# Transformer layer with latent and sliding-window attention, gates and gated FFN

A Trainium2 kernel in raw Bass, and a series of changes to it. Each change is traced through the code, then its result is given.

The weights stream through numbered slots: the sync engine loads `raw`, the scalar engine writes the high part `whi`, the vector engine writes the remainder `wlo`, and the tensor engine multiplies with both. The semaphores `w_raw`, `w_hi`, `w_lo` and `w_used` count these steps, and `after_slot` splits the slot two ahead of the one just used. The phases are input projection, gates, transposes and latent projections, attention blocks, gated branch mix, output projection, gate-up and down projection. Matmul results lie in the eight banks of `ps`, and semaphores such as `bank_empty`, `g_sig`, `b_prod`, `u_silu` and `u_prod` count the reads that free them. The gpsimd engine prepares constants, applies the rotary embedding and copies the new keys behind the cached ones.

## The inputs

The reference program's inputs, by name, type and shape:

~~~text
x_prompt: float32 [1, 512, 1024]
x_sample: float32 [8, 16, 1024]
cache_mla_ckv: float32 [1, 8, 128, 256]
cache_mla_kpe: float32 [1, 8, 128, 32]
cache_swa_k: float32 [1, 8, 128, 2, 64]
cache_swa_v: float32 [1, 8, 128, 2, 64]
g_pre_mix: float32 [1, 1024]
w_in: float32 [1, 1024, 3488]
g_q: float32 [1, 384]
w_uq: float32 [1, 384, 768]
g_kv: float32 [1, 256]
w_ukv: float32 [1, 256, 8, 128]
swa_sinks: float32 [1, 8]
w_branch: float32 [1, 2, 512, 1024]
w_out: float32 [1, 1024, 1024]
g_post_mix: float32 [1, 1024]
g_pre_ffn: float32 [1, 1024]
w_gate_up: float32 [1, 1024, 5632]
w_down: float32 [1, 2816, 1024]
g_post_ffn: float32 [1, 1024]
~~~

## The kernel

This version passes the check below. Parts that the changes do not touch are left out, as marked.

~~~python
from contextlib import ExitStack
import numpy as np
import concourse.bass as bass
from concourse import mybir
F32 = mybir.dt.float32
F32R = mybir.dt.float32r
BF16 = mybir.dt.bfloat16
ALU = mybir.AluOpType
ACT = mybir.ActivationFunctionType
AX_X = mybir.AxisListType.X
P = 128
D = 1024
SEQ = 512
STREAMS = 8
FRAMES = 16
PAST = 128
CHUNK = 64
TOK = SEQ + STREAMS * FRAMES
TILES = TOK // P
HALF = TOK // 2
KD = D // P
HEADS = 8
NOPE, ROPE, VDIM = 64, 32, 64
QK = NOPE + ROPE
QL, KVL = 384, 256
HD = 64
KV_HEADS = 2
MIX_COLS = 1440
IN_CHUNK = 480
DFF = 2816
KF = DFF // P
EPS = 1e-6
MLA_SCALE = QK ** -0.5
SWA_SCALE = HD ** -0.5
KEYS = PAST + FRAMES
C_KV, C_PE, C_QS, C_KS, C_VS = QL, QL + KVL, QL + KVL + ROPE, 1184, 1312
IN0, G0, G1, BR0, WO0, GU0, DN0 = 0, 12, 20, 28, 36, 44, 88
SLOTS = DN0 + KF
JOBS = (
# ... lines 40 to 46 left out
def job_engine(kind, n):
    if kind == "qlat":
        return "both"
    if kind == "ckv":
        return "dve"
    if kind == "qs":
        return "act"
    return "act" if n % 2 else "dve"
def job_counts():
    act = dve = 0
    out = []
    for kind, n in JOBS:
        who = job_engine(kind, n)
        act += who != "dve"
        dve += who != "act"
        out.append((act, dve))
    return out
JOB_COUNTS = job_counts()
BLOCKS = (
# ... lines 66 to 70 left out
def groups():
    ids, g = [], -1
    last = None
    for kind, a, _, _ in BLOCKS:
        key = (kind, 0 if kind == "swa_s" else a)
        if key != last:
            g += 1
            last = key
        ids.append(g)
    return ids
GROUP = groups()
NB = len(BLOCKS)
FIRST_OF = [n == 0 or GROUP[n - 1] != GROUP[n] for n in range(NB)]
LAST_OF = [n == NB - 1 or GROUP[n + 1] != GROUP[n] for n in range(NB)]
GROUP_KIND = {GROUP[n]: BLOCKS[n][0] for n in range(NB)}
NGROUPS = GROUP[-1] + 1
def lo_groups(upto):
    return sum(GROUP_KIND[g] != "mla_s" for g in range(upto))
def window(c):
    base = max(0, (c // 2 - 1)) * P
    return base, max(0, c - 2) * CHUNK - base, (c + 1) * CHUNK - base
def n_keys(block):
    kind, a, b, _ = block
    if kind == "swa_p":
        return window(a)[2]
    if kind == "mla_p":
        return (b + 1) * P
    return KEYS
def rope_tables():
    half = HD // 2
    inv = np.float32(10000.0) ** (-np.arange(half, dtype=np.float32) / np.float32(half))
    pos = np.concatenate([np.arange(SEQ), PAST + np.arange(STREAMS * FRAMES) % FRAMES]).astype(np.float32)
    ang = (pos[:, None] * inv[None, :].astype(np.float32)).astype(np.float32)
    shape = lambda a: np.ascontiguousarray(
        a.astype(np.float32).reshape(TILES, P, half).transpose(1, 0, 2).reshape(P, TILES * half))
    return shape(np.cos(ang)), shape(np.sin(ang))
def build_layer(nc, x_prompt, x_sample, cache_mla_ckv, cache_mla_kpe, cache_swa_k, cache_swa_v,
# ... lines 108 to 113 left out
    gates_dram = nc.dram_tensor("gates_scratch", (16, P, TOK), F32, kind="Internal").ap()
    x1_dram = nc.dram_tensor("x1_scratch", (P, TILES, D), F32, kind="Internal").ap()
# ... lines 116 to 120 left out
    def x_rows(t):
        return x_prompt[0, t * P:(t + 1) * P, :] if t < 4 else x_sample.rearrange("b t d -> (b t) d")
    def y_rows(t):
        return y_prompt[0, t * P:(t + 1) * P, :] if t < 4 else y_sample.rearrange("b t d -> (b t) d")
    SB0 = 16512
    def at(name, shape, word, dt=F32):
        return nc.alloc_sbuf_tensor_at(name, shape, dt, offset=SB0 + 4 * word)
# ... lines 128 to 155 left out
    def area(name, shape, word, dt=F32):
        return at(name, shape, 9600 + word, dt)
# ... lines 158 to 230 left out
    with ExitStack() as ctx:
        ps = ctx.enter_context(nc.psum_tensor("ps", [P, 8, 512], F32))
        def sem(name):
            return ctx.enter_context(nc.semaphore(name))
        x_in = [sem(f"x_in{t}") for t in range(TILES)]
        gpre_in, tab_in, wuq_in, wukv_in, sink_in = (sem(n) for n in ("gpre_in", "tab_in", "wuq_in", "wukv_in", "sink_in"))
        w_raw = [sem(f"w_raw{r}") for r in range(4)]
        w_hi, w_lo, w_used = sem("w_hi"), sem("w_lo"), sem("w_used")
        const_rdy, sink_rdy = sem("const_rdy"), sem("sink_rdy")
        h_ssq, h_sd, h_rs, h_norm, h_tr, h_hi_rdy = (sem(n) for n in ("h_ssq", "h_sd", "h_rs", "h_norm", "h_tr", "h_hi_rdy"))
# ... lines 241 to 243 left out
        pool_step, z_rdy, z_st, v_s_rdy = sem("pool_step"), sem("z_rdy"), sem("z_st"), sem("v_s_rdy")
        wuq_rdy, q_rdy, tails_rdy = sem("wuq_rdy"), sem("q_rdy"), sem("tails_rdy")
        g_sig = sem("g_sig")
        g_st = [sem("g_st0"), sem("g_st1")]
        job_full, job_act, job_dve = sem("job_full"), sem("job_act"), sem("job_dve")
        kpe_rdy = sem("kpe_rdy")
# ... lines 250 to 254 left out
        g_ld = [sem("g_ld0"), sem("g_ld1")]
        b_prod, b_sum, b_hi, b_lo = sem("b_prod"), sem("b_sum"), sem("b_hi"), sem("b_lo")
        wo_in, wo_mm = sem("wo_in"), sem("wo_mm")
        m_ssq, m_tot, m_sd, m_rs, m_sc, x1_rdy, x1_st = (
# ... lines 259 to 261 left out
        gpo_in, x1_in = sem("gpo_in"), sem("x1_in")
        u_silu, u_prod, u_hi, u_lo = sem("u_silu"), sem("u_prod"), sem("u_hi"), sem("u_lo")
        f_mm, f_ssq, f_tot, f_sd, f_rs, f_sc, y_rdy, y_st = (
            sem(n) for n in ("f_mm", "f_ssq", "f_tot", "f_sd", "f_rs", "f_sc", "y_rdy", "y_st"))
        block = ctx.enter_context(nc.Block())
        def job_emptied(eng, j):
            who = job_engine(*JOBS[j])
            act, dve = JOB_COUNTS[j]
            if who == "act":
                eng.wait_ge(job_act, act)
            else:
                eng.wait_ge(job_dve, dve)
        def job_index(kind, n):
            return JOBS.index((kind, n))
        def rope_out(eng, base, x1v, x2v, cosv, sinv, ta, tb, tc, td, outs):
            eng.tensor_tensor(ta, x1v, cosv, ALU.mult).then_inc(pool_step, 1)
            eng.tensor_tensor(tb, x2v, sinv, ALU.mult).then_inc(pool_step, 1)
            eng.tensor_tensor(tc, x2v, cosv, ALU.mult).then_inc(pool_step, 1)
            eng.tensor_tensor(td, x1v, sinv, ALU.mult).then_inc(pool_step, 1)
            eng.wait_ge(pool_step, base + 4)
            for part, x1o, x2o in outs:
                eng.tensor_tensor(x1o, part(ta), part(tb), ALU.subtract).then_inc(pool_step, 1)
                eng.tensor_tensor(x2o, part(tc), part(td), ALU.add).then_inc(pool_step, 1)
            eng.wait_ge(pool_step, base + 4 + 2 * len(outs))
            return base + 4 + 2 * len(outs)
        def job_copies(kind, n, bank):
            if kind == "ckv":
# ... lines 289 to 332 left out
        def _(sp):
            def load(r, src, width):
                dst = raw[:, r, 0:8 * 128] if width == 128 else raw[:, r, 0:2 * width]
                sp.dma_start(dst.rearrange("p (k n) -> p k n", n=width), src).then_inc(w_raw[r], 16)
# ... lines 337 to 347 left out
            with sp.Fori(0, 3) as it:
                for j in range(4):
                    sp.wait_ge(w_lo, it * 4 + (G0 + j + 1))
                    load(j, win_v[:, :, bass.ds(it * 512 + (MIX_COLS + (4 + j) * P), P)], P)
                    sp.wait_ge(g_sig, it * 4 + (j + 1))
                    sp.dma_start(gates_dram[bass.ds(it * 4 + j, 1)].rearrange("a p n -> (a p) n"),
                                 gate_s[:, j % 2, :]).then_inc(g_st[j % 2], 16)
            sp.wait_ge(job_full, JOBS1)
            sp.dma_start(c_ckv[:], cache_mla_ckv[0].rearrange("b s c -> s b c")).then_inc(cache_in, 16)
# ... lines 357 to 359 left out
            for j in range(4):
                sp.wait_ge(w_lo, G1 + 4 + j + 1)
                load(j, wbr_v[:, :, j * P:(j + 1) * P], P)
                sp.wait_ge(g_sig, 12 + j + 1)
                sp.dma_start(gates_dram[12 + j], gate_s[:, j % 2, :]).then_inc(g_st[j % 2], 16)
            sp.wait_ge(z_st, 16 * 24)
            sp.wait_ge(w_used, BR0)
            sp.dma_start(ckv_new[:], s_ckv[0].rearrange("b t c -> t b c")).then_inc(new_in, 16)
            sp.dma_start(v_new[:], s_v[0, :, PAST - FRAMES:PAST].rearrange("b t g d -> t b (g d)")).then_inc(new_in, 16)
            sp.wait_ge(pv_done, NB)
            sp.wait_ge(g_st[0], 16 * 8)
            sp.wait_ge(g_st[1], 16 * 8)
            gates_v = gates_dram.rearrange("(b m) p n -> m p b n", b=2)
            for m in range(2):
                sp.dma_start(gate_r[:, m], gates_v[m]).then_inc(g_ld[m], 16)
            for m in range(8):
# ... lines 376 to 380 left out
                if m < 6:
                    sp.wait_ge(b_prod, 2 * (m + 1))
                    sp.dma_start(gate_r[:, m % 2], gates_v[m + 2]).then_inc(g_ld[m % 2], 16)
            sp.wait_ge(w_used, WO0)
            sp.wait_ge(b_lo, 8)
            for t in range(TILES):
# ... lines 387 to 406 left out
            for u in range(KF - 4):
                if u == 1:
                    sp.wait_ge(w_used, DN0)
                    sp.wait_ge(x1_st, 16 * TILES)
                    sp.dma_start(x1_r[:], x1_dram).then_inc(x1_in, 16)
# ... lines 412 to 416 left out
                sp.dma_start(y_rows(t), f_t[:, t, :]).then_inc(y_st, 16)
            sp.wait_ge(y_st, 16 * TILES)
        @block.gpsimd
        def _(pool):
            pool.memset(ident[:], 0.0).then_inc(pool_step, 1)
            pool.memset(mask_q[:], 0.0).then_inc(pool_step, 1)
            pool.memset(mask_k[:], 0.0).then_inc(pool_step, 1)
            pool.memset(raw[:, :, 960:1024], 0.0).then_inc(pool_step, 1)
            pool.memset(eps_c[:], EPS).then_inc(pool_step, 1)
            pool.wait_ge(pool_step, 5)
            pool.memset(mask_q[:, 0:CHUNK], 1.0).then_inc(const_rdy, 1)
            pool.memset(mask_k[:, CHUNK:P], -1e30).then_inc(const_rdy, 1)
            pool.affine_select(out=ident[:], in_=ident[:], compare_op=ALU.not_equal, fill=1.0, base=0,
                               pattern=[[-1, P]], channel_multiplier=1).then_inc(const_rdy, 1)
            pool.wait_ge(wuq_in, 16)
            pool.tensor_copy(wuq_hi[:], wuq_raw[:]).then_inc(pool_step, 1)
            pool.wait_ge(pool_step, 6)
            pool.tensor_tensor(wuq_lo[:], wuq_raw[:], wuq_hi[:].bitcast(F32), ALU.subtract).then_inc(wuq_rdy, 1)
            pool.wait_ge(wuq_rdy, 1)
            pool.wait_ge(sink_in, 16 * 9)
            for u in range(2):
                pool.tensor_copy(sink_c[64 * u:64 * u + 64, 0:4], sink_b[64 * u:64 * u + 64, u:8:2]).then_inc(pool_step, 1)
            pool.wait_ge(pool_step, 8)
            pool.tensor_scalar(nsink_c[:, 0:5], sink_c[:, 0:5], -1.0, None, ALU.mult).then_inc(sink_rdy, 1)
            pool.wait_ge(bank_empty, 25)
            pool.wait_ge(tab_in, 16 * 4)
            pool.tensor_copy(v_s[:], z[:, :, C_VS:MIX_COLS]).then_inc(v_s_rdy, 1)
            qk = z[:, :, C_QS:C_VS].rearrange("p t (h d) -> p t h d", d=HD)
            pairs = z[:, :, C_QS:C_KS].rearrange("p t (i g d) -> p t i g d", i=4, g=2)
            qk_outs = [(lambda v, g=g: v[:, :, 4 * g:4 * g + 4, :], pairs[:, :, :, g, 0:32], pairs[:, :, :, g, 32:64])
                       for g in range(2)]
            qk_outs.append((lambda v: v[:, :, 8:10, :], qk[:, :, 8:10, 0:32], qk[:, :, 8:10, 32:64]))
            cos_b = cos_t[:].unsqueeze(2).to_broadcast([P, TILES, 10, 32])
            sin_b = sin_t[:].unsqueeze(2).to_broadcast([P, TILES, 10, 32])
            n = rope_out(pool, 8, qk[:, :, :, 0:32], qk[:, :, :, 32:64], cos_b, sin_b,
                         rope_a[:], rope_b[:], rope_c[:], rope_d[:], qk_outs)
            pe_v = z[:, :, C_PE:C_QS]
            n = rope_out(pool, n, pe_v[:, :, 0:16], pe_v[:, :, 16:32], cos_t[:, :, 0:32:2], sin_t[:, :, 0:32:2],
                         rope_a[:, :, 0, 0:16], rope_b[:, :, 0, 0:16], rope_c[:, :, 0, 0:16], rope_d[:, :, 0, 0:16],
                         [(lambda v: v, pe_v[:, :, 0:16], pe_v[:, :, 16:32])])
            pool.wait_ge(z_rs, 2)
            for i, (lo, width, g_b) in enumerate(((0, QL, gq_b), (QL, KVL, gkv_b))):
                part = z[:, :, lo:lo + width]
# ... lines 460 to 467 left out
            def out(dst, src):
                pool.dma_start(dst, src).then_inc(z_st, 16)
# ... lines 470 to 475 left out
            for b in range(STREAMS):
                rows = slice(b * FRAMES, (b + 1) * FRAMES)
                out(s_k[0, b, PAST - FRAMES:PAST].rearrange("s g d -> s (g d)"), z[rows, 4, C_KS:C_VS])
                out(s_v[0, b, PAST - FRAMES:PAST].rearrange("s g d -> s (g d)"), z[rows, 4, C_VS:MIX_COLS])
            out(s_k[0, :, 0:PAST - FRAMES], cache_swa_k[0, :, FRAMES:PAST])
            out(s_v[0, :, 0:PAST - FRAMES], cache_swa_v[0, :, FRAMES:PAST])
            job_emptied(pool, JOBS1 - 1)
            job_emptied(pool, JOBS1 - 2)
            cos_q = cos_t[:, :, 0:32:2].unsqueeze(2).to_broadcast([P, TILES, HEADS, 16])
            sin_q = sin_t[:, :, 0:32:2].unsqueeze(2).to_broadcast([P, TILES, HEADS, 16])
            n = rope_out(pool, n, q_t[:, :, :, NOPE:NOPE + 16], q_t[:, :, :, NOPE + 16:QK], cos_q, sin_q,
                         qro_a[:], qro_b[:], qro_c[:], qro_d[:],
                         [(lambda v: v, q_t[:, :, :, NOPE:NOPE + 16], q_t[:, :, :, NOPE + 16:QK])])
            pool.tensor_copy(eps_c[:, 1:2], eps_c[:, 0:1]).then_inc(q_rdy, 1)
            for ct in range(2):
                pool.tensor_copy(ckv_Ta[:, ct, :, PAST:KEYS],
                                 ckv_T[:, ct, SEQ:TOK].rearrange("p (b t) -> p b t", t=FRAMES)).then_inc(tails_rdy, 1)
            pool.tensor_copy(k_Ta[:, :, PAST:KEYS], ks_T[:, SEQ:TOK].rearrange("p (b t) -> p b t", t=FRAMES)).then_inc(tails_rdy, 1)
            pool.wait_ge(tails_rdy, 3)
            pool.tensor_copy(kpe_Ta[64:96, :, PAST:KEYS],
                             kpe_T[64:96, SEQ:TOK].rearrange("p (b t) -> p b t", t=FRAMES)).then_inc(tails_rdy, 1)
            pool.wait_ge(z_st, 16 * 24)
        @block.scalar
        def _(act):
            act.dma_start(gpre_b[:], g_pre_mix.to_broadcast([P, D])).then_inc(gpre_in, 16)
            act.dma_start(wuq_raw[:], w_uq[0].rearrange("(k p) n -> p k n", p=P)).then_inc(wuq_in, 16)
            act.dma_start(cos_t[:], cos_dram.rearrange("p (t c) -> p t c", t=TILES)).then_inc(tab_in, 16)
            act.dma_start(sin_t[:], sin_dram.rearrange("p (t c) -> p t c", t=TILES)).then_inc(tab_in, 16)
            act.dma_start(gq_b[:], g_q.to_broadcast([P, QL])).then_inc(tab_in, 16)
            act.dma_start(gkv_b[:], g_kv.to_broadcast([P, KVL])).then_inc(tab_in, 16)
            for k in range(2):
                act.dma_start(w_uk[:, k], w_ukv[0, k * P:(k + 1) * P, :, 0:NOPE]).then_inc(wukv_in, 16)
                act.dma_start(w_uv[:, k], w_ukv[0, k * P:(k + 1) * P, :, NOPE:NOPE + VDIM]).then_inc(wukv_in, 16)
            act.dma_start(sink_b[:], swa_sinks.to_broadcast([P, HEADS])).then_inc(sink_in, 16)
            for h in range(HEADS):
                act.dma_start(sink_c[h * FRAMES:(h + 1) * FRAMES, 4:5],
                              swa_sinks[:, h:h + 1].to_broadcast([FRAMES, 1])).then_inc(sink_in, 16)
            def split_hi(s, r, arrived):
                act.wait_ge(w_raw[r], arrived)
                act.activation(whi[:, r % 2, :], raw[:, r, :], ACT.Copy).then_inc(w_hi, 1)
            def after_slot(base, it, j):
                s = it * 4 + (base + j)
                act.wait_ge(w_used, s + 1)
                r = (base + j + 2) % 4
                split_hi(s, r, it * 16 + 16 * ((base + j + 2) // 4 + 1))
            act.wait_ge(const_rdy, 3)
            for t in range(TILES):
# ... lines 523 to 535 left out
                               ps[:, 5 + n % 3, :].rearrange("p (k n) -> p k n", k=4), ACT.Copy).then_inc(h_hi_rdy, 1)
            with act.Fori(0, 3) as it:
                for j in range(4):
                    after_slot(IN0, it, j)
            act.wait_ge(bank_empty, 25)
            for i, (lo, width) in enumerate(((0, QL), (QL, KVL))):
                for t in range(TILES):
                    if i or t:
                        act.wait_ge(z_ssq, i * TILES + t)
                    act.activation(junk_h[:, 0:width], z[:, t, lo:lo + width], ACT.Square,
                                   accum_out=ssq_z[:, i, t:t + 1]).then_inc(z_ssq, 1)
            for i, width in enumerate((QL, KVL)):
                act.wait_ge(z_ssq, 2 * TILES)
                act.activation(sd_z[:, i, 0:TILES], ssq_z[:, i, 0:TILES], ACT.Sqrt, scale=1.0 / width,
                               bias=eps_c[:, 0:1]).then_inc(z_sd, 1)
            def gates(base):
                with act.Fori(0, 2) as it:
                    for j in range(4):
                        after_slot(base, it, j)
                        b = 2 * (j % 2)
                        act.activation(gate_s[:, j % 2, :].rearrange("p (n c) -> p n c", n=2), ps[:, b:b + 2, 0:HALF],
                                       ACT.Sigmoid).then_inc(g_sig, 1)
                        act.wait_ge(g_st[(j + 1) % 2], it * 32 + (base - G0) * 8 + 16 * ((j - 1) // 2 + 1))
            def job(j):
                kind, n = JOBS[j]
                bank = ps[:, 4 + j % 4, :]
                who = job_engine(kind, n)
                if who == "dve":
                    return
                act.wait_ge(job_full, j + 1)
                if kind == "qlat":
                    act.activation(ql_hi[:, :, n * P:(n + 1) * P], bank[:, 0:384].rearrange("p (k n) -> p k n", k=3),
                                   ACT.Copy).then_inc(job_act, 1)
                else:
                    copies = job_copies(kind, n, bank)
                    for i, (dst, src) in enumerate(copies):
                        ins = act.activation(dst, src, ACT.Copy)
                    ins.then_inc(job_act, 1)
            gates(G0)
            for j in range(JOBS1):
                job(j)
            gates(G1)
            act.wait_ge(g_st[0], 16 * 8)
            act.wait_ge(g_st[1], 16 * 8)
            for j in range(JOBS1, len(JOBS)):
                job(j)
# ... lines 582 to 616 left out
            def o_evac(k):
                g = GROUP[k]
                act.wait_ge(pv_done, k + 1)
                copies = o_copies(k, True)
                for dst, src in copies:
                    ins = act.activation(dst, src, ACT.Copy)
                ins.then_inc(o_hi, 1)
# ... lines 624 to 633 left out
            with act.Fori(0, 2) as it:
                for j in range(4):
                    after_slot(BR0, it, j)
                    act.wait_ge(b_sum, it * 4 + (j + 1))
                    act.activation(m_hi[:, bass.ds(it * 4 + j, 1), :].rearrange("p a n -> p (a n)"),
                                   mix_s[:, j % 2, :], ACT.Copy).then_inc(b_hi, 1)
            for half in range(2):
                for j in range(4):
                    after_slot(WO0 + 4 * half, 0, j)
                for t in range(TILES):
                    act.wait_ge(bank_empty, 25 + 5 * half + t + 1)
# ... lines 645 to 670 left out
            with act.Fori(0, 11) as it:
                for q in range(2):
                    after_slot(GU0, it, 2 * q)
                    act.activation(silu_s[:, q, :].rearrange("p (n c) -> p n c", n=2), ps[:, 4 * q:4 * q + 2, 0:HALF],
                                   ACT.Silu).then_inc(u_silu, 1)
                    after_slot(GU0, it, 2 * q + 1)
                    act.wait_ge(u_prod, it * 2 + (q + 1))
                    act.activation(gu_hi[:, bass.ds(it * 2 + q, 1), :].rearrange("p a n -> p (a n)"), gu_s[:, q, :],
                                   ACT.Copy).then_inc(u_hi, 1)
            for half in range(2):
                for j in range(KF // 2):
                    u = half * (KF // 2) + j
                    if u + 2 < KF:
                        act.wait_ge(w_used, DN0 + u + 1)
                        s2 = DN0 + u + 2
                        split_hi(s2, s2 % 4, 16 * (s2 // 4 + 1))
# ... lines 687 to 697 left out
        def _(pe):
            def mm3(out, left, right, first, last):
                pe.matmul(out, left[1], right[0], start=first, stop=False)
                pe.matmul(out, left[0], right[1], start=False, stop=False)
                return pe.matmul(out, left[0], right[0], start=False, stop=last)
            def wide(r, act_hi, act_lo, banks, k0, k1):
                for k in range(k0, k1):
                    for n, bank in enumerate(banks):
                        w = slice(k * P, (k + 1) * P)
                        rows = slice(n * HALF, (n + 1) * HALF)
                        ins = mm3(ps[:, bank, 0:HALF], (whi[:, r, w], wlo[:, r, w]),
                                  (act_hi[:, k - k0, rows], act_lo[:, k - k0, rows]), k == k0, k == k1 - 1)
                return ins
            def tall(s_wait, r, width, a_hi, a_lo, k0, k_last, bank_wait, mm_sem):
                pe.wait_ge(w_lo, s_wait)
                for kk in range(2):
                    k = k0 + kk
                    for t in range(TILES):
# ... lines 716 to 721 left out
                        if k == k_last and t < TILES - 1:
                            ins.then_inc(mm_sem, 1)
                ins.then_inc(w_used, 1)
            pe.wait_ge(const_rdy, 3)
            for n in range(2 * TILES):
                t, half = divmod(n, 2)
                pe.wait_ge(h_norm, t + 1)
                if n >= 3:
                    pe.wait_ge(bank_empty, n - 2)
                for k in range(4):
                    c = (4 * half + k) * P
                    ins = pe.transpose(ps[:, 5 + n % 3, k * P:(k + 1) * P], x_t[:, t, c:c + P], ident[:])
                ins.then_inc(h_tr, 1)
            pe.wait_ge(bank_empty, 2 * TILES)
            with pe.Fori(0, 3) as it:
                for j in range(4):
                    tall(it * 4 + (j + 1), j % 2, IN_CHUNK, h_hi, h_lo, 2 * j, KD - 1,
                         lambda t: pe.wait_ge(bank_empty, it * 5 + (2 * TILES - 5 + t + 1)), z_mm)
            def gates(base):
                with pe.Fori(0, 2) as it:
                    for j in range(4):
                        pe.wait_ge(w_lo, it * 4 + (base + j + 1))
                        b = 2 * (j % 2)
                        wide(j % 2, h_hi, h_lo, (b, b + 1), 0, KD).then_inc(w_used, 1)
                        pe.wait_ge(g_sig, it * 4 + (base - G0 + j))
            pe.wait_ge(bank_empty, 25)
            gates(G0)
            def job(j):
                kind, n = JOBS[j]
                bank = ps[:, 4 + j % 4, :]
                if j >= 4:
                    job_emptied(pe, j - 4)
                c = slice(n * P, (n + 1) * P)
                if kind == "qlat":
                    for i in range(3):
                        ins = pe.transpose(bank[:, i * P:(i + 1) * P], z[:, n, i * P:(i + 1) * P], ident[:])
                elif kind == "ckv":
                    for i, c0 in enumerate((C_KV, C_KV + P, C_KS)):
                        pe.transpose(bank[:, i * P:(i + 1) * P], z[:, n, c0:c0 + P], ident[:])
                    ins = pe.transpose(bank[0:32, 384:512], z[:, n, C_PE:C_QS], ident[:])
                elif kind == "qs":
                    for i in range(4):
                        c0 = C_QS + i * P
                        ins = pe.transpose(bank[:, i * P:(i + 1) * P], z[:, n, c0:c0 + P], ident[:])
                elif kind == "uq":
                    t, half = divmod(n, 2)
                    job_emptied(pe, job_index("qlat", t))
                    if n == 0:
                        pe.wait_ge(wuq_rdy, 1)
                        pe.wait_ge(z_st, 16 * 24)
                    rows = slice(t * P, (t + 1) * P)
# ... lines 773 to 818 left out
            for j in range(JOBS1, len(JOBS)):
                job(j)
            pe.wait_ge(g_sig, 16)
            for j in range(len(JOBS) - 4, len(JOBS)):
                job_emptied(pe, j)
            pe.wait_ge(kpe_rdy, 1)
            pe.wait_ge(tails_rdy, 4)
            pe.wait_ge(new_in, 32)
            pe.wait_ge(v_s_rdy, 1)
            def scores(i):
# ... lines 829 to 832 left out
                if kind == "swa_p":
                    base, lo, hi = window(a)
                    rows = slice(64 * b, 64 * b + 64)
                    ins = pe.matmul(out[:, lo:hi], qs_T[rows, a, 2 * c:2 * c + 2, :],
                                    ks_T[rows, base + lo:base + hi], start=True, stop=True)
                elif kind == "swa_s":
                    for g in range(2):
# ... lines 840 to 852 left out
            def turn(k):
                kind, a, _, _ = BLOCKS[k]
                nk = n_keys(BLOCKS[k])
                pe.wait_ge(s_norm, k + 1)
                if k >= 2:
                    pe.wait_ge(pt_rdy, k - 1)
                for i in range(-(-nk // P)):
                    n = min(P, nk - i * P)
                    ins = pe.transpose(ps[0:n, 3 + k % 2, i * P:(i + 1) * P], probs[:, k % 3, i * P:i * P + n], ident[:])
                ins.then_inc(pt_full, 1)
            def outputs(k):
# ... lines 864 to 871 left out
                if kind == "swa_p":
                    base, lo, hi = window(a)
                    pieces = []
                    for i in range(-(-hi // P)):
                        p0, p1 = max(lo - i * P, 0), min(hi - i * P, P)
                        pieces.append((base // P + i, i, p0, p1))
                    for u in range(2):
                        for n, (kt, i, p0, p1) in enumerate(pieces):
# ... lines 880 to 906 left out
                    turn(i - 2)
                if i >= 3:
                    outputs(i - 3)
            pe.wait_ge(o_hi, NGROUPS - 1)
            pe.wait_ge(o_lo, lo_groups(NGROUPS - 1))
            for h in range(HEADS):
                for ct in range(2):
                    ins = pe.matmul(ps[64 * (h % 2):64 * (h % 2) + 64, 5 + NGROUPS % 2, (h // 2) * P:(h // 2 + 1) * P],
                                    w_uv[:, ct, h, :], olat[:, ct, h, :], start=(ct == 0), stop=(ct == 1))
            ins.then_inc(pv_done, 1)
            pe.wait_ge(o_hi, NGROUPS + 1)
            pe.wait_ge(o_lo, lo_groups(NGROUPS) + 1)
            with pe.Fori(0, 2) as it:
                for j in range(4):
                    pe.wait_ge(w_lo, it * 4 + (BR0 + j + 1))
                    b = 4 * (j % 2)
                    wide(j % 2, om_hi, om_lo, (b, b + 1), 0, 4)
                    wide(j % 2, os_hi, os_lo, (b + 2, b + 3), 4, 8).then_inc(w_used, 1)
                    pe.wait_ge(b_prod, it * 8 + 2 * j)
            def wo_bank(t, half):
                pe.wait_ge(bank_empty, 25 + 5 * half - 5 + t + 1)
            for half in range(2):
                for j in range(4):
                    if half == 0:
                        if j == 0:
                            pe.wait_ge(b_prod, 16)
                        pe.wait_ge(b_lo, 2 * (j + 1))
                    tall(WO0 + 4 * half + j + 1, j % 2, 512, m_hi, m_lo, 2 * j, KD - 1,
                         lambda t, half=half: wo_bank(t, half), wo_mm)
            for n in range(2 * TILES):
                t, half = divmod(n, 2)
                pe.wait_ge(h2_norm, t + 1)
                if n >= 3:
                    pe.wait_ge(bank_empty, 35 + n - 2)
                for k in range(4):
                    c = (4 * half + k) * P
                    ins = pe.transpose(ps[:, 5 + n % 3, k * P:(k + 1) * P], h2n[:, t % 2, c:c + P], ident[:])
                ins.then_inc(h2_tr, 1)
            pe.wait_ge(bank_empty, 35 + 2 * TILES)
            with pe.Fori(0, 11) as it:
                for q in range(2):
                    for i in range(2):
                        u = 2 * q + i
                        pe.wait_ge(w_lo, it * 4 + (GU0 + u + 1))
                        wide(u % 2, h2_hi, h2_lo, (2 * u, 2 * u + 1), 0, KD).then_inc(w_used, 1)
                    pe.wait_ge(u_silu, it * 2 + q)
                    pe.wait_ge(u_prod, it * 2 + q)
            for half in range(2):
                for j in range(KF // 2):
                    u = half * (KF // 2) + j
                    if half == 0:
                        if j == 0:
                            pe.wait_ge(u_silu, KF)
                            pe.wait_ge(u_prod, KF)
                        pe.wait_ge(u_lo, 2 * (j + 1))
                    tall(DN0 + u + 1, u % 2, 512, gu_hi, gu_lo, 2 * j, KF - 1,
                         lambda t, half=half: pe.wait_ge(bank_empty, 45 + 5 * half - 5 + t + 1), f_mm)
        @block.vector
        def _(dve):
            def split_lo(s1, r):
                dve.wait_ge(w_hi, s1)
                dve.tensor_tensor(wlo[:, r % 2, :], raw[:, r, :], whi[:, r % 2, :].bitcast(F32),
                                  ALU.subtract).then_inc(w_lo, 1)
            def after_slot(base, it, j):
                split_lo(it * 4 + (base + j + 3), (base + j + 2) % 4)
            dve.wait_ge(gpre_in, 16)
            for t in range(TILES):
# ... lines 974 to 986 left out
            with dve.Fori(0, 3) as it:
                for j in range(4):
                    if j == 3:
                        for t in range(TILES):
                            if t < TILES - 1:
                                dve.wait_ge(z_mm, it * 4 + (t + 1))
                            else:
                                dve.wait_ge(w_used, it * 4 + 4)
                            dve.tensor_copy(z[:, t, bass.ds(it * IN_CHUNK, IN_CHUNK)],
                                            ps[:, t, 0:IN_CHUNK]).then_inc(bank_empty, 1)
                    after_slot(IN0, it, j)
            for i in range(2):
                dve.wait_ge(z_sd, i + 1)
                dve.reciprocal(r_z[:, i, 0:TILES], sd_z[:, i, 0:TILES]).then_inc(z_rs, 1)
            def gates(base):
                with dve.Fori(0, 2) as it:
                    for j in range(4):
                        after_slot(base, it, j)
            def job(j):
                kind, n = JOBS[j]
                bank = ps[:, 4 + j % 4, :]
                who = job_engine(kind, n)
                if who == "act":
                    return
                if kind == "qlat":
                    dve.wait_ge(job_act, JOB_COUNTS[j][0])
                    c = slice(n * P, (n + 1) * P)
                    dve.tensor_tensor(ql_lo[:, :, c], bank[:, 0:384].rearrange("p (k n) -> p k n", k=3),
                                      ql_hi[:, :, c].bitcast(F32), ALU.subtract).then_inc(job_dve, 1)
                    return
                dve.wait_ge(job_full, j + 1)
                for dst, src in job_copies(kind, n, bank):
                    ins = dve.tensor_copy(dst, src)
                ins.then_inc(job_dve, 1)
            gates(G0)
            for j in range(JOBS1):
                job(j)
            gates(G1)
            dve.wait_ge(w_used, BR0)
            dve.tensor_copy(k_T[64:96, :, :], kpe_T[64:96, 0:SEQ].unsqueeze(1).to_broadcast([32, HEADS, SEQ])).then_inc(kpe_rdy, 1)
            for j in range(JOBS1, len(JOBS)):
# ... lines 1028 to 1065 left out
            def o_evac(k):
                g = GROUP[k]
                if GROUP_KIND[g] == "mla_s":
                    return
                dve.wait_ge(o_hi, g + 1)
                for (dst, src), (hi_part, _) in zip(o_copies(k, False), o_copies(k, True)):
                    ins = dve.tensor_tensor(dst, src, hi_part.bitcast(F32), ALU.subtract)
                ins.then_inc(o_lo, 1)
# ... lines 1074 to 1083 left out
            with dve.Fori(0, 2) as it:
                for j in range(4):
                    m = it * 4 + j
                    dve.wait_ge(w_used, it * 4 + (BR0 + j + 1))
                    dve.wait_ge(g_ld[j % 2], it * 32 + 16 * (j // 2 + 1))
                    for b, to in enumerate((mix_a, mix_b)):
                        bank = 4 * (j % 2) + 2 * b
                        dve.tensor_tensor(to[:].rearrange("p (n c) -> p n c", n=2), ps[:, bank:bank + 2, 0:HALF],
                                          gate_r[:, j % 2, b, :].rearrange("p (n c) -> p n c", n=2),
                                          ALU.mult).then_inc(b_prod, 1)
                    dve.wait_ge(b_prod, it * 8 + 2 * (j + 1))
                    dve.tensor_tensor(mix_s[:, j % 2, :], mix_a[:], mix_b[:], ALU.add).then_inc(b_sum, 1)
                    after_slot(BR0, it, j)
                    dve.wait_ge(b_hi, it * 4 + (j + 1))
                    dve.tensor_tensor(m_lo[:, bass.ds(m, 1), :].rearrange("p a n -> p (a n)"), mix_s[:, j % 2, :],
                                      m_hi[:, bass.ds(m, 1), :].rearrange("p a n -> p (a n)").bitcast(F32),
                                      ALU.subtract).then_inc(b_lo, 1)
            for half in range(2):
                for j in range(4):
                    if j == 3:
                        for t in range(TILES):
                            if t < TILES - 1:
                                dve.wait_ge(wo_mm, 4 * half + t + 1)
                            else:
                                dve.wait_ge(w_used, WO0 + 4 * half + 4)
                            dve.tensor_copy(x1[:, t, half * 512:(half + 1) * 512], ps[:, t, :]).then_inc(bank_empty, 1)
                    after_slot(WO0 + 4 * half, 0, j)
            dve.wait_ge(wo_in, 16 * (TILES + 2))
            for i in range(TILES + 2):
# ... lines 1113 to 1141 left out
            with dve.Fori(0, 11) as it:
                for q in range(2):
                    after_slot(GU0, it, 2 * q)
                    dve.wait_ge(w_used, it * 4 + (GU0 + 2 * q + 2))
                    dve.wait_ge(u_silu, it * 2 + (q + 1))
                    dve.tensor_tensor(gu_s[:, q, :].rearrange("p (n c) -> p n c", n=2), ps[:, 4 * q + 2:4 * q + 4, 0:HALF],
                                      silu_s[:, q, :].rearrange("p (n c) -> p n c", n=2), ALU.mult).then_inc(u_prod, 1)
                    after_slot(GU0, it, 2 * q + 1)
                    dve.wait_ge(u_hi, it * 2 + (q + 1))
                    f = bass.ds(it * 2 + q, 1)
# ... lines 1152 to 1154 left out
            for half in range(2):
                for j in range(KF // 2):
                    u = half * (KF // 2) + j
                    if j == KF // 2 - 1:
                        for t in range(TILES):
                            if t < TILES - 1:
                                dve.wait_ge(f_mm, 4 * half + t + 1)
                            else:
                                dve.wait_ge(w_used, DN0 + u + 1)
                            dve.tensor_copy(f_t[:, t, half * 512:(half + 1) * 512], ps[:, t, :]).then_inc(bank_empty, 1)
                    if u + 2 < KF:
# ... lines 1166 to 1181 left out
_INS = ["x_prompt", "x_sample", "cache_mla_ckv", "cache_mla_kpe", "cache_swa_k", "cache_swa_v", "g_pre_mix", "w_in",
        "g_q", "w_uq", "g_kv", "w_ukv", "swa_sinks", "w_branch", "w_out", "g_post_mix", "g_pre_ffn", "w_gate_up",
        "w_down", "g_post_ffn"]
_OUTS = [(1, SEQ, D), (STREAMS, FRAMES, D), (1, 1, SEQ, KVL), (1, 1, SEQ, ROPE), (1, 1, PAST, KV_HEADS, HD),
         (1, 1, PAST, KV_HEADS, HD), (1, STREAMS, FRAMES, KVL), (1, STREAMS, FRAMES, ROPE),
         (1, STREAMS, PAST, KV_HEADS, HD), (1, STREAMS, PAST, KV_HEADS, HD)]
def kernel(**inputs):
# ... lines 1189 to 1192 left out
    for name in _INS:
        a = np.ascontiguousarray(inputs[name])
        arrays[f"in_{name}"] = a
        args.append(nc.dram_tensor(f"in_{name}", a.shape, mybir.dt.from_np(a.dtype), kind="ExternalInput").ap())
    for i, shape in enumerate(_OUTS):
        args.append(nc.dram_tensor(f"out_{i}", shape, F32, kind="ExternalOutput").ap())
# ... lines 1199 to 1202 left out
~~~

## The check

Each version is built for the chip and then run in the instruction-level simulator with its race detector on. The run must end, and the outputs must be finite and agree with the reference within bounds. A version can fail by a data race (a PSUM bank conflict among them), a semaphore race, a deadlock, NaN or inf, wrong values, a read of memory that it has not written, or a refusal by the build. The simulator fills memory that was never written with NaN and refuses most reads of bytes that still belong to an earlier tile.

## Change 1, to the kernel above

~~~diff
--- before.py
+++ after.py
@@ -551,11 +551,15 @@
             def gates(base):
                 with act.Fori(0, 2) as it:
                     for j in range(4):
-                        after_slot(base, it, j)
                         b = 2 * (j % 2)
+                        act.wait_ge(w_used, it * 4 + (base + j + 1))
+                        if j >= 2:
+                            act.wait_ge(g_st[j % 2], it * 32 + (base - G0) * 8 + 16)
                         act.activation(gate_s[:, j % 2, :].rearrange("p (n c) -> p n c", n=2), ps[:, b:b + 2, 0:HALF],
                                        ACT.Sigmoid).then_inc(g_sig, 1)
-                        act.wait_ge(g_st[(j + 1) % 2], it * 32 + (base - G0) * 8 + 16 * ((j - 1) // 2 + 1))
+                        after_slot(base, it, j)
+                    for u in range(2):
+                        act.wait_ge(g_st[u], it * 32 + (base - G0) * 8 + 32)
             def job(j):
                 kind, n = JOBS[j]
                 bank = ps[:, 4 + j % 4, :]
@@ -922,7 +926,6 @@
                     b = 4 * (j % 2)
                     wide(j % 2, om_hi, om_lo, (b, b + 1), 0, 4)
                     wide(j % 2, os_hi, os_lo, (b + 2, b + 3), 4, 8).then_inc(w_used, 1)
-                    pe.wait_ge(b_prod, it * 8 + 2 * j)
             def wo_bank(t, half):
                 pe.wait_ge(bank_empty, 25 + 5 * half - 5 + t + 1)
             for half in range(2):
@@ -949,8 +952,6 @@
                         u = 2 * q + i
                         pe.wait_ge(w_lo, it * 4 + (GU0 + u + 1))
                         wide(u % 2, h2_hi, h2_lo, (2 * u, 2 * u + 1), 0, KD).then_inc(w_used, 1)
-                    pe.wait_ge(u_silu, it * 2 + q)
-                    pe.wait_ge(u_prod, it * 2 + q)
             for half in range(2):
                 for j in range(KF // 2):
                     u = half * (KF // 2) + j
~~~

In the scalar engine's `gates`, the change puts the sigmoid ahead of `after_slot` and rearranges the `g_st` waits, and it removes the tensor engine's `b_prod`, `u_silu` and `u_prod` waits from two loops. Two things are to be checked: whether each half of `gate_s` has been stored before a sigmoid rewrites it, and whether the branch and gate-up banks of `ps` have been read before `wide` refills them.

For each gate slot the sync engine waits for `g_sig`, then stores `gate_s[:, j % 2, :]` and adds 16 to `g_st[j % 2]`. A trip of four slots adds 32 to each semaphore, and the eight slots of `gates(G0)` add 64, which is `(base - G0) * 8` for `G1`. At `j` = 2 and 3 the sigmoid waits for the trip's first 16, the store of the slot that filled that half. The two waits for `+ 32` that close a trip cover the stores of `j` = 2 and 3 before the next trip rewrites the halves.

Branch slot `s + 2` refills the banks of `s`. The vector engine waits for `b_prod` at `it * 8 + 2 * (j + 1)` before the `after_slot` that splits `s + 2`, and `w_lo` admits `s + 2` only after that split.

Gate-up banks return four slots later. The vector engine passes `u_silu`, then `u_hi`, which the scalar engine raises only after `u_prod`. The refilling slots are split in the next pair's `after_slot` calls, behind both waits, so `w_lo` implies both reads.

Verdict: it passes the check.

Result: the version passed the check.

## Change 2, to the kernel above

~~~diff
--- before.py
+++ after.py
@@ -432,12 +432,12 @@
             pool.tensor_copy(wuq_hi[:], wuq_raw[:]).then_inc(pool_step, 1)
             pool.wait_ge(pool_step, 6)
             pool.tensor_tensor(wuq_lo[:], wuq_raw[:], wuq_hi[:].bitcast(F32), ALU.subtract).then_inc(wuq_rdy, 1)
-            pool.wait_ge(wuq_rdy, 1)
             pool.wait_ge(sink_in, 16 * 9)
             for u in range(2):
                 pool.tensor_copy(sink_c[64 * u:64 * u + 64, 0:4], sink_b[64 * u:64 * u + 64, u:8:2]).then_inc(pool_step, 1)
             pool.wait_ge(pool_step, 8)
             pool.tensor_scalar(nsink_c[:, 0:5], sink_c[:, 0:5], -1.0, None, ALU.mult).then_inc(sink_rdy, 1)
+            pool.wait_ge(wuq_rdy, 1)
             pool.wait_ge(bank_empty, 25)
             pool.wait_ge(tab_in, 16 * 4)
             pool.tensor_copy(v_s[:], z[:, :, C_VS:MIX_COLS]).then_inc(v_s_rdy, 1)
@@ -491,7 +491,6 @@
                 pool.tensor_copy(ckv_Ta[:, ct, :, PAST:KEYS],
                                  ckv_T[:, ct, SEQ:TOK].rearrange("p (b t) -> p b t", t=FRAMES)).then_inc(tails_rdy, 1)
             pool.tensor_copy(k_Ta[:, :, PAST:KEYS], ks_T[:, SEQ:TOK].rearrange("p (b t) -> p b t", t=FRAMES)).then_inc(tails_rdy, 1)
-            pool.wait_ge(tails_rdy, 3)
             pool.tensor_copy(kpe_Ta[64:96, :, PAST:KEYS],
                              kpe_T[64:96, SEQ:TOK].rearrange("p (b t) -> p b t", t=FRAMES)).then_inc(tails_rdy, 1)
             pool.wait_ge(z_st, 16 * 24)
~~~

The change moves the gpsimd wait on `wuq_rdy` from before the sink copies to after the `nsink_c` instruction, and removes its wait for `tails_rdy` to reach 3. Two things are to be checked: whether the sink instructions touch no bytes that the `wuq_lo` subtraction is still using, and whether the `kpe_Ta` copy and the tensor engine's reads of the tails are ordered after everything they depend on.

The subtraction into `wuq_lo[:]` covers 128 partitions, and the sink copies touch only `sink_b` and `sink_c`, so no byte is shared. The cores do meet, though. Gpsimd work is dealt to the Q7 cores from the instruction's first partition, sixteen to a core. The `u` = 1 copy starts at partition 64, so core 0 reads 64 to 79, which core 4 reads in the subtraction.

The Trainium skill ("GPSIMD Engine Reference") states that a core starts the next instruction once its own share is done. Between the subtraction and that copy stand only the `u` = 0 copy and `pool.wait_ge(sink_in, 16 * 9)`, which counts DMAs; `wuq_rdy` is awaited after `nsink_c`. Core 0 can therefore read partitions 64 to 79 while core 4 is still there, which can corrupt data or hang the engine.

The second place has the same fault: `kpe_Ta[64:96, ...]` also starts at 64, unordered behind the `k_Ta` copy. The tensor engine's `tails_rdy` wait for 4 still counts four completions. The sink copy comes earlier in the program, so it is met first.

Verdict: it fails with a data race.

Result: the version failed with a data race.

~~~text
RaceCondition: Serialization hazard (Pool instruction with Q7 core 4 reading SBUF partitions 64-79 then Pool instruction with Q7 core 0 reading SBUF partitions 64-79): the earlier instruction is Pool instruction #15 and engine Pool is only synchronized with Pool instructions through #14 when the current instruction issues; two Q7 cores both reading, or both writing, the same 16 SBUF partitions at the same time can corrupt data and hang the Pool engine (seen on trn2 hardware). Make the Pool engine wait for the earlier instruction's completion before it issues the current one.
Earlier instruction:
[cut]
~~~

## Change 3, on top of change 1

~~~diff
--- before.py
+++ after.py
@@ -747,7 +747,6 @@
                         pe.wait_ge(w_lo, it * 4 + (base + j + 1))
                         b = 2 * (j % 2)
                         wide(j % 2, h_hi, h_lo, (b, b + 1), 0, KD).then_inc(w_used, 1)
-                        pe.wait_ge(g_sig, it * 4 + (base - G0 + j))
             pe.wait_ge(bank_empty, 25)
             gates(G0)
             def job(j):
@@ -926,6 +925,7 @@
                     b = 4 * (j % 2)
                     wide(j % 2, om_hi, om_lo, (b, b + 1), 0, 4)
                     wide(j % 2, os_hi, os_lo, (b + 2, b + 3), 4, 8).then_inc(w_used, 1)
+                    pe.wait_ge(b_prod, it * 8 + 2 * j)
             def wo_bank(t, half):
                 pe.wait_ge(bank_empty, 25 + 5 * half - 5 + t + 1)
             for half in range(2):
~~~

The change removes the tensor engine's `g_sig` wait from each slot of `gates`, and puts back its `b_prod` wait in the branch loop. Two things are to be checked: whether the sigmoid has finished reading a slot's two banks of `ps` before `wide` refills them two slots later, and whether the restored wait asks for a `b_prod` count that is reached without further tensor engine work.

For gate slot `s` the scalar engine waits for `w_used` at `s + 1`, issues the sigmoid on `ps[:, b:b + 2, 0:HALF]`, and then calls `after_slot`, whose `split_hi` of slot `s + 2` brings `w_hi` to `s + 3`. The vector engine's `split_lo` waits for that count and brings `w_lo` to `s + 3`. Slot `s + 2` has the same `b`, and its `wide` waits for `w_lo` at `s + 3`.

The Trainium skill ("PSUM — Partial Sum Buffer") states that ScalarE's queue is strict FIFO and that an engine-attached increment fires on completion. The sigmoid stands ahead of the split, so its reads are over when `w_hi` rises. The chain runs on from slot 18 to 20, where `G1` begins, and `pe.wait_ge(g_sig, 16)` covers the last slots before `scores`.

The restored wait asks for `it * 8 + 2 * j`, two products for each earlier branch slot, and 0 at the first. Those products need `w_used` of at most `it * 4 + BR0 + j`, which the tensor engine has already raised. The `w_hi` and `b_hi` counts between them rest on the same slots.

Verdict: it passes the check.

Result: the version passed the check.

## Change 4, on top of change 1

~~~diff
--- before.py
+++ after.py
@@ -747,7 +747,6 @@
                         pe.wait_ge(w_lo, it * 4 + (base + j + 1))
                         b = 2 * (j % 2)
                         wide(j % 2, h_hi, h_lo, (b, b + 1), 0, KD).then_inc(w_used, 1)
-                        pe.wait_ge(g_sig, it * 4 + (base - G0 + j))
             pe.wait_ge(bank_empty, 25)
             gates(G0)
             def job(j):
@@ -952,6 +951,8 @@
                         u = 2 * q + i
                         pe.wait_ge(w_lo, it * 4 + (GU0 + u + 1))
                         wide(u % 2, h2_hi, h2_lo, (2 * u, 2 * u + 1), 0, KD).then_inc(w_used, 1)
+                    pe.wait_ge(u_silu, it * 2 + q)
+                    pe.wait_ge(u_prod, it * 2 + q)
             for half in range(2):
                 for j in range(KF // 2):
                     u = half * (KF // 2) + j
~~~

The change removes the tensor engine's `g_sig` wait from each slot of `gates`, and puts back its `u_silu` and `u_prod` waits in the gate-up loop. Two things are to be checked: whether the restored waits ask for counts that are reached without further tensor engine work, and whether `w_lo` admits a `gates` slot only after the sigmoid has read the banks of `ps` that it refills.

After each gate-up pair `q` the tensor engine asks for `it * 2 + q` on `u_silu` and on `u_prod`, which is one for every earlier pair and 0 for the first. The silu of a pair follows `w_used` for its first slot, and the product follows `w_used` for its second slot and `u_silu`. Both slots of every earlier pair have been counted by then, and the intervening `u_hi` count follows `u_prod`. The restored waits need no later matmul.

In `gates` the scalar engine issues the sigmoid of slot `s` before `after_slot`. The `split_hi` inside it serves slot `s + 2` and raises `w_hi` to `s + 3`; `split_lo` waits for that and raises `w_lo` to `s + 3`. The tensor engine requires this same count, `it * 4 + (base + j + 1)` at slot `s + 2`, before `wide` refills the two banks that `b = 2 * (j % 2)` repeats.

ScalarE's queue is strict FIFO, so a completed split means that the sigmoid ahead of it has read its banks. The final slots, 26 and 27, are covered by `pe.wait_ge(g_sig, 16)` before the attention blocks.

Verdict: it passes the check.

Result: the version passed the check.

## Change 5, to the kernel above

~~~diff
--- before.py
+++ after.py
@@ -743,7 +743,6 @@
                         pe.wait_ge(w_lo, it * 4 + (base + j + 1))
                         b = 2 * (j % 2)
                         wide(j % 2, h_hi, h_lo, (b, b + 1), 0, KD).then_inc(w_used, 1)
-                        pe.wait_ge(g_sig, it * 4 + (base - G0 + j))
             pe.wait_ge(bank_empty, 25)
             gates(G0)
             def job(j):
~~~

The change removes the wait on `g_sig` that the tensor engine makes after each `wide` call in `gates`. Two things are to be checked: whether the scalar engine's sigmoid has finished reading a slot's two banks of `ps` before `wide` writes them again two slots later, and whether the sigmoids of the last `gates` slots have finished before the attention blocks write those banks.

In `gates(G0)` slot 12 fills banks 0 and 1, and slot 14 has `j` = 2 and fills them again. In the scalar engine's `gates`, `after_slot(base, it, j)` comes before the sigmoid. At slot 12 it waits for `w_used` at 13 and issues `split_hi` for slot 14, which raises `w_hi` to 15; the sigmoid on `ps[:, b:b + 2, 0:HALF]` is issued behind it.

The vector engine's `split_lo` needs only `w_hi` at 15 and then raises `w_lo` to 15. That is the count for which the tensor engine waits at slot 14. Neither count says anything about the sigmoid of slot 12, and no wait on `g_sig` is left in the tensor engine's loop. Its first matmul of slot 14 can write bank 0 while the sigmoid reads it. The Trainium skill ("PSUM — Partial Sum Buffer") states that two engines in one bank and quadrant are not arbitrated and raise an error.

The second place holds: `pe.wait_ge(g_sig, 16)` stands before `scores`, and two calls of eight slots give 16 sigmoids. The collision comes earlier, inside `gates`.

Verdict: it fails with a data race.

Result: the version failed with a data race.

~~~text
PsumBankConflict: PSUM bank conflict (core 0): PE WRITE(ps) and the earlier Activation READ(ps) both use PSUM bank 0, partitions 0-31, and nothing orders them: the earlier instruction is Activation instruction #67 and engine PE is only synchronized with Activation instructions through #66. Two engines may not access one 2048-byte PSUM bank within the same 32-partition quadrant at the same time, reads included and whether or not their bytes overlap (here partitions 0-127 on Activation and 0-127 on PE): the bank is one single-ported RAM per partition and the hardware does not arbitrate. On trn2 the NEFF runs to completion and NRT reports TRAINIUM_NC_ERROR_TYPE_PSUM_COLLISION (NRT_EXEC_COMPLETED_WITH_ERR, code 1004), a colliding read can return corrupted data and a colliding Activation or DVE write is mostly dropped; measured for every pairing of a PE write, an Activation read or write and a DVE read or write in one block, clean across quadrants and across banks. Order the two with a semaphore wait, or put them on different banks. (neuron-cc's scheduler fences such pairs, in a pass concourse does not run; Tile serializes the accesses to each PSUM bank.)
[cut]
~~~
